# A change to a kernel

A Trainium2 kernel in raw Bass for eight cores. Each change is traced through the code before it is run; then its result is given, and at the end why.

## The inputs

From the reference program:

~~~python
D_MODEL = 1024
BATCH = 4
SEQ = 4096
DEPTH = 1
PLE_DIM = 256
HEAD_DIM = 64
DILATED_CFG = ((128, 1), (512, 4), (2048, 16))
N_GROUPS = 3
HEADS_PER_GROUP = 8
ATT_HEADS = N_GROUPS * HEADS_PER_GROUP
ATT_QKV = ATT_HEADS * HEAD_DIM
ATT_OUT = HEADS_PER_GROUP * HEAD_DIM
ROT_DIM = HEAD_DIM // 4
ROPE_THETA = 500000.0
GLA_HEADS = 4
GLA_DK = 128
GLA_DV = 256
GLA_KEY = GLA_HEADS * GLA_DK
GLA_VAL = GLA_HEADS * GLA_DV
GLA_GATE_RANK = 16
GLA_TAU = 16.0
GLA_CHUNK = 64
EPS = 1e-6
IN_SPLITS = (ATT_QKV, ATT_QKV, ATT_QKV, ATT_OUT,
             GLA_KEY, GLA_KEY, GLA_VAL, GLA_GATE_RANK, GLA_VAL,
             D_MODEL, D_MODEL)
IN_COLS = sum(IN_SPLITS)
def setup_inputs(seed: int = 0) -> dict:
    key = jax.random.key(seed)
    ks = jax.random.split(key, 18)
    f32 = jnp.float32
    def nrm(k, shape, fan_in):
        return jax.random.normal(k, shape, f32) * (fan_in ** -0.5)
    def gain(k, shape):
        return 1.0 + 0.1 * jax.random.normal(k, shape, f32)
    return {
        "x": jax.random.normal(ks[0], (BATCH, SEQ, D_MODEL), f32),
        "p": jax.random.normal(ks[1], (DEPTH, BATCH, SEQ, PLE_DIM), f32),
        "positions": jnp.broadcast_to(jnp.arange(SEQ, dtype=jnp.int32), (BATCH, SEQ)),
        "norm_g": gain(ks[2], (DEPTH, D_MODEL)),
        "w_in": nrm(ks[3], (DEPTH, D_MODEL, IN_COLS), D_MODEL),
        "qk_norm_q": gain(ks[4], (DEPTH, HEAD_DIM)),
        "qk_norm_k": gain(ks[5], (DEPTH, HEAD_DIM)),
        "gla_gate_w2": nrm(ks[6], (DEPTH, GLA_GATE_RANK, GLA_KEY), GLA_GATE_RANK),
        "gla_gate_b": 0.1 * jax.random.normal(ks[7], (DEPTH, GLA_KEY), f32),
        "gla_norm_g": gain(ks[8], (DEPTH, GLA_DV)),
        "w_att_proj": nrm(ks[9], (DEPTH, ATT_OUT, D_MODEL), ATT_OUT),
        "w_gla_proj": nrm(ks[10], (DEPTH, GLA_VAL, D_MODEL), GLA_VAL),
        "w_out": nrm(ks[11], (DEPTH, D_MODEL, D_MODEL), D_MODEL),
        "ple_norm_g": gain(ks[12], (DEPTH, D_MODEL)),
        "w_ple_gate": nrm(ks[13], (DEPTH, D_MODEL, D_MODEL), D_MODEL),
        "w_ple": nrm(ks[14], (DEPTH, PLE_DIM, D_MODEL), PLE_DIM),
    }
~~~

## The kernel

This version passes the check below. Parts that the changes do not touch are left out, as marked.

~~~python
import numpy as np
import ml_dtypes
import concourse.bass as bass
import concourse.mybir as mybir
from concourse.bass_utils import run_bass_kernel_spmd
F32 = mybir.dt.float32
BF16 = mybir.dt.bfloat16
I32 = mybir.dt.int32
AF = mybir.ActivationFunctionType
ALU = mybir.AluOpType
AX = mybir.AxisListType
NPBF = ml_dtypes.bfloat16
D = 1024
T = 2048
NT = T // 128
# ... lines 16 to 41 left out
        self.J = B - 16 // d
# ... lines 43 to 88 left out
class Memory:
    def __init__(self, nc):
# ... lines 91 to 94 left out
        self.banks = [nc.alloc_psum_tensor("bank%d" % i, [128, 512], F32).ap() for i in range(8)]
        self.bankb = [b.bitcast(BF16) for b in self.banks]
    def dram(self, nc):
        def din(name, shape, dt):
            return nc.dram_tensor(name, list(shape), dt, kind="ExternalInput").ap()
# ... lines 100 to 121 left out
        self.scru = nc.dram_tensor("scru", [T, D], BF16, kind="Internal").ap()
        self.scr = {4: nc.dram_tensor("scr4", [T, 520], BF16, kind="Internal").ap(),
                    16: nc.dram_tensor("scr16", [T, 520], BF16, kind="Internal").ap()}
# ... lines 125 to 136 left out
        self.ident = self.cbf[:, 0:128]
# ... lines 138 to 153 left out
        self.pTb = [self.alloc("pTb", [128, T], BF16)]
# ... lines 155 to 188 left out
    def sbuf_gla(self, tables, base):
# ... lines 190 to 193 left out
        self.ktT = [second[:, 8192 + k * 512:8192 + (k + 1) * 512] for k in range(8)]
# ... lines 195 to 202 left out
        self.ek = self.ring("ek", 2, [128, 512], F32)
        self.glr = self.alloc("glr", [128, 512], BF16)
        self.w2s = self.alloc("w2s", [128, 512], BF16)
        self.ktk4 = self.ring("ktk", 2, [128, 4, 4, 128], BF16)
# ... lines 207 to 209 left out
        qt = self.alloc("qtT", [128, 8, 4, 128], BF16)
        self.qtT = [qt[:, k] for k in range(8)]
        self.xn = [qt[:, 2 * k:2 * k + 2].rearrange("p a i t -> p (a i t)") for k in (2, 3)]
        late = self.alloc("late", [128, 2, 1024], BF16)
        self.U = self.alloc("U", [128, 4, 256], F32)
        vg = self.alloc("vg", [128, 2, 1024], BF16)
        am = self.alloc("am", [128, 2, 512], BF16)
        ubst = self.alloc("ubst", [128, 2, 8, 128], BF16)
        ubb = self.alloc("ubb", [128, 2, 1024], BF16)
        self.dec = self.alloc("dec", [128, 4, 16], F32)
        self.ss1 = self.alloc("ssx", [128, 32], F32)
        self.nr = self.ring("nr", 5, [128, 4], F32)
        self.ss3 = self.alloc("ss", [128, 4], F32)
        self.Sb = [late[:, k] for k in range(2)]
        self.vg = [vg[:, k] for k in range(2)]
# ... lines 225 to 231 stand in the diff
        self.kd = [[k[:, i] for i in range(4)] for k in self.kd4]
        self.xt += [ubst.rearrange("p a c t -> p (a c t)").bitcast(F32), self.U.rearrange("p h e -> p (h e)")]
# ... lines 234 to 251 left out
        self.ubT = self.hTh.rearrange("p c t -> p (c t)").rearrange("p (j c t) -> p j c t", c=8, t=128)
        self.top = base
        self.wfc = self.ring("wfc", 3, [128, 28, 128], BF16)
        self.sg = self.ring("sg", 2, [128, 512], F32)
# ... lines 256 to 268 left out
    def sbuf_final(self, base, limit):
        first = self.hTo.rearrange("p c t -> p (c t)").bitcast(F32)
        second = self.hTh.rearrange("p c t -> p (c t)").bitcast(F32)
        self.x1 = [(first if J < 8 else second)[:, (J % 8) * 1024:(J % 8 + 1) * 1024] for J in range(NT)]
# ... lines 273 to 275 left out
        self.xnT = [(third if J < 8 else fourth)[:, (J % 8) * 1024:(J % 8 + 1) * 1024].rearrange("p (c t) -> p c t", t=128)
                    for J in range(NT)]
        self.o5 = self.ring("of", 2, [128, D], F32)
        self.xn5 = self.ring("xm", 2, [128, D], BF16)
# ... lines 280 to 284 left out
        self.ss5 = self.alloc("ss", [128, NT], F32)
        self.sg5 = self.xt5[0:2]
# ... lines 287 to 290 left out
SIGNALS = (
    "cbf_in", "ngb_in", "w2_in", "const_b", "pos_in", "x_in0", "x_in1", "x_in2", "x_in3", "wgl_in", "wk_in0", "wk_in1", "wq_in", "wv_in", "w1_in", "w2_in0", "w2_in1", "w2_in2",
    "x_sq", "x_ln", "x_rs", "xn", "x_tr", "hT",
    "posf", "ang", "angstep", "angle", "table",
    "v_one", "k_mm", "v_mm", "q_mm", "k_free", "v_free", "q_free", "sqk", "sqq", "ssq", "lnv", "rs", "rt1", "rt2",
# ... lines 296 to 307 stand in the diff
    sp_attention(nc, m, s)
    sp_final(nc, m, s)
def sp_gla(nc, m, s):
    sp = nc.sync
    def x_load(t):
        j = X_ORDER[t]
        if t >= 4:
            sp.wait_ge(s["xn"], t - 3)
        sp.dma_start(out=m.xt[t % 4], in_=m.xs[j * 128:(j + 1) * 128, :]).then_inc(s["x_in%d" % (t % 4)], 16)
    for dst, src in ((m.w2rep, m.w2_d), (m.parts, m.parts_d), (m.gbT, m.gb_d)):
        sp.dma_start(out=dst, in_=src).then_inc(s["w2_in"], 16)
    x_load(0)
    x_load(1)
    sp.dma_start(out=m.cbf, in_=m.cbf_d).then_inc(s["cbf_in"], 16)
    sp.dma_start(out=m.ngb, in_=m.ng_d).then_inc(s["ngb_in"], 16)
    x_load(2)
    x_load(3)
    sp.wait_ge(s["wk_in0"], 32)
    for t in range(4, 8):
        x_load(t)
    for dst, src in ((m.trif, m.trif_d), (m.gqb, m.gq_d), (m.gkb, m.gk_d), (m.gqk, m.gqk_d), (m.gnb, m.gn_d)):
# ... lines 329 to 334 stand in the diff
    sp.dma_start(out=m.invt, in_=m.invf).then_inc(s["pos_in"], 16)
def sp_attention(nc, m, s):
    sp = nc.sync
    last = GRP[2][0]
    for i, a, b, c, e in iterations():
        if b is not None and b.d == 1 and not b.halo:
            if b.J == 0:
                for k in range(3):
                    sp.wait_ge(s["st_out%d" % k], 16 * len(range(k, 32, 3)))
            if b.J >= 3:
                sp.wait_ge(s["pv"], 4 * (32 + b.J - 3) + 4)
            for nat, dd in ((m.nat4, 4), (m.nat16, 16)):
                sp.dma_start(out=nat[b.J % 3].rearrange("p b e -> p (b e)"),
                             in_=m.scr[dd][b.J * 128:(b.J + 1) * 128, :]).then_inc(s["nat_in%d" % (b.J % 3)], 16)
        if a is not None and a.d == 1 and not a.halo:
            if a.J == 0:
                sp.wait_ge(s["k_mm"], last.n + 1)
# ... lines 352 to 359 stand in the diff
            row0 = (512 * c.J + c.r) if c.d == 4 else c.r
            sp.dma_start(out=m.scr[c.d][row0:row0 + 127 * c.d + 1:c.d, :],
                         in_=m.ost[c.m % 3].rearrange("p b e -> p (b e)")).then_inc(s["st_out%d" % (c.m % 3)], 16)
FC_PART = ((4, 0), (8, 4), (8, 12), (8, 20))
def sp_final(nc, m, s):
# ... lines 365 to 374 stand in the diff
    pe_z(nc, m, s)
    pe_merge(nc, m, s)
    pe_final(nc, m, s)
def hT_wait(eng, s, n):
    eng.wait_ge(s["hT"], n)
def attn_project(nc, m, s, b, tile, col, done):
    pe = nc.tensor
    W = m.wbuf[b.gidx % 2][:, :, col:col + 512]
# ... lines 383 to 385 left out
    for c in range(8):
        mm = pe.matmul(m.banks[tile % 3], lhsT=m.hsrc(b.L0, 128, b.d, c), rhs=W[:, c, :], start=(c == 0), stop=(c == 7))
    mm.then_inc(s[done], 1)
def pe_attention(nc, m, s):
    pe = nc.tensor
    def transposes(b):
        pvw = m.bankb[3].rearrange("p (w c t) -> p w c t", w=2, t=128)
        if b.n >= 1:
            pe.wait_ge(s["kT"], b.n)
        if b.m >= 1:
            pe.wait_ge(s["qT"], b.m)
        if b.d == 1 and b.J >= 3:
            pe.wait_ge(s["ua"], b.J - 2)
        pe.wait_ge(s["rot"], b.n + 1)
        for w in range(1 if b.halo else 2):
            flat = m.kqn[b.n % 3][:, w].rearrange("p h e -> p (h e)")
            for c in range(4):
                t = pe.transpose(out=pvw[:, w, c, :], in_=flat[:, c * 128:(c + 1) * 128], identity=m.ident)
        t.then_inc(s["tr"], 1)
    def out_transposes(e):
        pvt = m.bankb[3][:, 0:512].rearrange("p (c t) -> p c t", t=128)
        flat = m.uab[e.J % 2].rearrange("p h e -> p (h e)")
        pe.wait_ge(s["uab"], 2 * e.J + 2)
        last = GRP[2][min(e.J + 3, 16)]
        pe.wait_ge(s["kT"], last.n + 1)
        pe.wait_ge(s["qT"], last.m + 1)
        if e.J >= 1:
            pe.wait_ge(s["ua"], e.J)
        for k in range(4):
            t = pe.transpose(out=pvt[:, k, :], in_=flat[:, k * 128:(k + 1) * 128], identity=m.ident)
        t.then_inc(s["ua_tr"], 1)
    def scores(b, st):
# ... lines 418 to 428 left out
        for pi in range(2):
            hp = 2 * st + pi
            for kk, kt in ((0, pkT), (1, kT)):
# ... lines 432 to 435 left out
                mm = pe.matmul(yb[:, reg], lhsT=kt[64:128, hp, :], rhs=qT[64:128, hp, :], start=False, stop=end,
                               skip_group_check=True)
        mm.then_inc(s["scores"], 1)
    def others(b, st):
        J = b.J
# ... lines 441 to 446 left out
        pe.matmul(out, lhsT=m.ident, rhs=m.nat4[J % 3][:, st, :], start=True, stop=False, skip_group_check=True)
        pe.matmul(out, lhsT=m.ident, rhs=m.nat16[J % 3][:, st, :], start=False, stop=False, skip_group_check=True)
    def pv(b, st, which):
        e = 4 * b.m + 2 * st + which
        V, pV, PT = m.V[b.n % 7], m.V[(b.n - 1) % 7], m.PT[e % 4]
        bank = m.banks[6 + st]
# ... lines 453 to 457 left out
        for pi in range(2):
            h = 2 * (2 * st + pi) + which
            reg = bank[:, (h % 4) * 65:(h % 4) * 65 + 65]
            pe.matmul(reg, lhsT=PT[:, (2 * pi) * 128:(2 * pi + 1) * 128], rhs=pV[:, h, :], start=(b.d != 1), stop=False,
                      skip_group_check=True)
# ... lines 463 to 479 stand in the diff
        if i in GROUP_START[1:3]:
            pe.wait_ge(s["w2_in%d" % (GROUP_START.index(i) - 1)], 96)
# ... lines 482 to 487 left out
        if e is not None:
            out_transposes(e)
# ... lines 490 to 497 left out
        if c is not None:
            if c.d == 1:
                others(c, 1)
            pv(c, 1, 0)
# ... lines 502 to 509 stand in the diff
                pe.wait_ge(s["k_free"], NB)
                pe.wait_ge(s["v_free"], NB)
# ... lines 512 to 516 left out
def unit_tile(u):
    return (u // 4) % 2 * 4 + u % 4
def pe_gla(nc, m, s):
    pe = nc.tensor
    pe.wait_ge(s["cbf_in"], 16)
    def x_transposes(t):
        pe.wait_ge(s["xn"], t + 1)
        if t >= 26:
            pe.wait_ge(s["hT"], t)
        elif t >= 2:
            pe.wait_ge(s["hT"], t - 1)
        pv = m.bankb[x_bank(t)].rearrange("p (c t) -> p c t", t=128)
        for c in range(8):
# ... lines 530 to 536 stand in the diff
        for c in range(8):
            mm = pe.matmul(bank, lhsT=m.Wglr[:, c, :], rhs=hs[c], start=(c == 0), stop=(c == 7))
        mm.then_inc(s["glr_ps"], 1)
    def logits(u):
# ... lines 541 to 544 left out
        if u >= 21:
            pe.wait_ge(s["qtT"], u - 16)
        pe.matmul(m.banks[0], lhsT=m.w2s[:, h * 128:(h + 1) * 128], rhs=m.glr, start=True, stop=True).then_inc(
            s["lgt_ps"], 1)
    def k_proj(u):
        h = u % 4
        bank = m.banks[(1, 3)[u % 2] if u < 16 else 1]
# ... lines 552 to 561 left out
        for c in range(8):
            mm = pe.matmul(bank, lhsT=m.Wkg[:, c, h * 128:(h + 1) * 128], rhs=hs[c], start=(c == 0), stop=(c == 7))
        mm.then_inc(s["k_ps"], 1)
    def q_proj(u):
        h = u % 4
        bank = m.banks[3 if u < 20 else 0]
        if 17 <= u < 20:
            pe.wait_ge(s["qtT"], u - 16)
        if u == 16:
            pe.wait_ge(s["ktT"], 16)
# ... lines 572 to 574 left out
        hs = unit_tokens(m, u)
        for c in range(8):
# ... lines 577 to 591 stand in the diff
        t.then_inc(s["kt_ps"], 1)
    def halo_rows(c):
        if c == 0:
            pe.wait_ge(s["ktk"], 16)
            pe.wait_ge(s["hT"], 26)
        if c >= 2:
            pe.wait_ge(s["gt"], c - 1)
        for k in range(16):
            it, i = 3 - k // 4, k % 4
            mm = pe.matmul(m.banks[6 + c % 2], lhsT=m.xg[k][:, c * 128:(c + 1) * 128], rhs=m.kd[it][i],
                           start=(k == 0), stop=(k == 15))
        mm.then_inc(s["gt_ps"], 1)
    def halo_state(c):
        pe.wait_ge(s["gt"], c + 1)
# ... lines 606 to 608 left out
        for h in range(4):
            mm = pe.matmul(m.banks[4 + h // 2][:, (h % 2) * 256:(h % 2 + 1) * 256], lhsT=m.GT[c % 2][:, h * 128:(h + 1) * 128],
# ... lines 611 to 613 left out
    def values(j):
        for half in range(2):
# ... lines 616 to 620 left out
            for c in range(8):
                mm = pe.matmul(m.banks[3 + half], lhsT=m.hTo[:, c, j * 128:(j + 1) * 128],
                               rhs=m.Wvg[:, c, half * 512:(half + 1) * 512], start=(c == 0), stop=(c == 7))
            mm.then_inc(s["v_ps"], 1)
    def inner(j):
        n, i = j // 4, j % 4
        pe.wait_ge(s["qtT"], 4 * n + 4)
        pe.wait_ge(s["ktT"], 16 + 4 * n + 4)
        if j == 0:
            pe.wait_ge(s["sb0"], 2)
        else:
            pe.wait_ge(s["am"], j)
        for h in range(4):
            u = 16 + 4 * n + h
            mm = pe.matmul(m.banks[5][:, h * 128:(h + 1) * 128], lhsT=m.ktT[unit_tile(u)][:, i * 128:(i + 1) * 128],
                           rhs=m.qtT[unit_tile(u)][:, i, :], start=True, stop=True)
# ... lines 637 to 643 stand in the diff
                h = 2 * hp + hh
                mm = pe.matmul(m.banks[3 + hp][:, hh * 256:(hh + 1) * 256], lhsT=m.ktk[4 * (n % 2) + i][:, h, :],
                               rhs=m.vg[j % 2][:, h * 256:(h + 1) * 256], start=True, stop=True)
            mm.then_inc(s["kv_ps"], 1)
    def outputs(j):
        n, i = j // 4, j % 4
        pe.wait_ge(s["am"], j + 1)
        pe.wait_ge(s["vg"], 2 * j + 2)
        for hp in range(2):
            if j == 0:
                pe.wait_ge(s["gt"], 8)
            else:
                pe.wait_ge(s["ubb"], 4 * (j - 1) + 2 * hp + 2)
            for hh in range(2):
# ... lines 658 to 660 left out
                if j >= 1:
                    pe.wait_ge(s["Sb"], 4 * (j - 1) + h + 1)
                pe.matmul(reg, lhsT=m.qtT[unit_tile(u)][:, i, :], rhs=m.Sb[(j + 1) % 2][:, h * 256:(h + 1) * 256],
                          start=True, stop=False)
# ... lines 665 to 682 stand in the diff
    gate_rows(0, m.banks[4])
    k_proj(0)
    pe.wait_ge(s["w2part"], 7)
    logits(0)
    for u in range(16):
# ... lines 688 to 694 left out
        if u >= 1:
            k_transposes(u - 1)
        for t in X_STEPS[1 + u]:
            x_transposes(t)
    for x in range(4):
# ... lines 700 to 702 left out
        if x == 0:
            k_proj(u)
            k_transposes(15)
# ... lines 706 to 712 stand in the diff
            halo_state(2 * x - 1)
        halo_rows(2 * x + 1)
        if X_STEPS[17 + x]:
            x_transposes(X_STEPS[17 + x][1])
# ... lines 717 to 735 stand in the diff
            k_proj(u)
        if j == 12:
            pe.wait_ge(s["w1_in"], 96)
            pe.wait_ge(s["qtT"], 16)
            pe.wait_ge(s["ef"], 32)
            attn_project(nc, m, s, ALLB[0], ALLB[0].kt, 512, "k_mm")
        if j == 14:
            pe.wait_ge(s["ktT"], 32)
            attn_project(nc, m, s, ALLB[0], ALLB[0].vt, 1024, "v_mm")
# ... lines 745 to 757 stand in the diff
    tg, which, fc = Z_TILES[k]
    W = m.Wzg if which == "g" else m.Wza
    if k >= 8:
        pe.wait_ge(s["sz"], k - 7)
    for c in range(8):
        mm = pe.matmul(m.banks[k % 8], lhsT=W[:, c, fc * 128:(fc + 1) * 128],
                       rhs=m.hTo[:, c, tg * 512:(tg + 1) * 512], start=(c == 0), stop=(c == 7))
    mm.then_inc(s["z_ps"], 1)
# ... lines 766 to 772 left out
def pe_merge(nc, m, s):
    pe = nc.tensor
    for it in range(32):
# ... lines 776 to 783 left out
        B = [m.banks[(4 * it + k) % 8] for k in range(4)]
        for p, (poff, nk, goff) in enumerate(((0, 4, 4), (12, 8, 20))):
# ... lines 786 to 798 left out
            for c in range(8):
                mm = pe.matmul(B[2 * p + 1], lhsT=wt[:, goff + c, :], rhs=m.hTo[:, c, tok], start=(c == 0), stop=(c == 7))
            mm.then_inc(s["y_ps"], 1)
def pe_final(nc, m, s):
# ... lines 803 to 805 left out
    pe.wait_ge(s["sg"], 62)
    def out_proj(J):
        if J % 4 == 0:
            pe.wait_ge(s["yT"], 29 + J // 4)
        for half in range(2):
            if J >= 2:
                pe.wait_ge(s["x1"], 2 * (J - 2) + half + 1)
            for c in range(8):
# ... lines 814 to 855 stand in the diff
def act_program(nc, m, s):
    act_gla(nc, m, s)
# ... lines 858 to 863 left out
def act_turns(nc, m, s, lo, hi):
# ... lines 865 to 872 left out
    for i, a, b, c, e in iterations():
        if not lo <= i < hi:
            continue
        if i == 0:
            act.wait_ge(s["kv_ps"], 30)
            act.wait_ge(s["qtT"], 16)
# ... lines 879 to 885 stand in the diff
        if own_before is not None:
            inverse_root(own_before.n + own_before.m + 1)
# ... lines 888 to 920 left out
def act_gla(nc, m, s):
# ... lines 922 to 933 left out
        for k, dst in enumerate((m.sinT, m.cosT)):
# ... lines 935 to 940 left out
    def gate(u):
        ef = m.ef[u % 2]
        act.wait_ge(s["lgt_ps"], u + 1)
        if u >= 2:
            act.wait_ge(s["ek"], u - 1)
        if u >= 18:
            act.wait_ge(s["qtT"], u - 17)
            act.wait_ge(s["dec"], u - 17)
        if u == 0:
            act.wait_ge(s["negb"], 1)
        act.activation(out=ef, in_=m.banks[0], func=AF.Exp, scale=-1.0, bias=m.negb[:, u % 4:u % 4 + 1]).then_inc(s["ef"], 1)
        act.wait_ge(s["ef"], u + 1)
        act.activation(out=ef, in_=ef, func=AF.Ln, bias=1.0).then_inc(s["sp"], 1)
# ... lines 954 to 975 left out
    def values(j):
        for half in range(2):
# ... lines 978 to 981 left out
            act.activation(out=m.vg[j % 2][:, half * 512:(half + 1) * 512], in_=m.banks[3 + half], func=AF.Copy).then_inc(
                s["vg"], 1)
    def states(j):
        for h in range(4):
            act.wait_ge(s["U"], 4 * j + h + 1)
            act.wait_ge(s["dec"], 4 * (j // 4) + h + 1)
            if j >= 1:
                act.wait_ge(s["o_ps"], 2 * (j - 1) + h // 2 + 1)
            act.activation(out=m.Sb[j % 2][:, h * 256:(h + 1) * 256], in_=m.U[:, h, :], func=AF.Copy,
                           scale=m.dec[:, h, j:j + 1]).then_inc(s["Sb"], 1)
    def norms(j):
        for h in range(4):
            act.wait_ge(s["o_ps"], 2 * j + h // 2 + 1)
            if h == 0 and j >= 1:
                act.wait_ge(s["ubb"], 4 * j)
# ... lines 997 to 1003 stand in the diff
        act.activation(out=m.ss3, in_=m.ss3, func=AF.Ln, scale=1.0 / 256, bias=EPS).then_inc(s["oln"], 1)
        act.wait_ge(s["oln"], j + 1)
        act.activation(out=m.ss3, in_=m.ss3, func=AF.Exp, scale=-0.5).then_inc(s["ors"], 1)
# ... lines 1007 to 1009 left out
    gate(0)
    stats(4)
    stats(5)
    for u in range(16):
        decays(u)
        gate(u + 1)
# ... lines 1016 to 1028 left out
    for half in range(2):
# ... lines 1030 to 1055 left out
def act_merge(nc, m, s):
# ... lines 1057 to 1059 left out
    for it in range(32):
        for p in range(2):
# ... lines 1062 to 1064 left out
            act.activation(out=m.sg[p], in_=m.banks[(4 * it + 2 * p + 1) % 8], func=AF.Sigmoid).then_inc(s["sg"], 1)
def act_final(nc, m, s):
# ... lines 1067 to 1069 left out
    def stats(J):
        col = m.ss5[:, J:J + 1]
        act.wait_ge(s["x1"], 2 * J + 2)
        if J >= 1:
            act.wait_ge(s["f_sq"], J)
# ... lines 1075 to 1100 stand in the diff
    dve_attention(nc, m, s)
    dve_z(nc, m, s)
    dve_merge(nc, m, s)
    dve_final(nc, m, s)
def dve_positions(nc, m, s):
# ... lines 1106 to 1109 left out
    v.tensor_tensor(out=m.ang, in0=m.posf.to_broadcast([128, NB, 8]), in1=m.invt.unsqueeze(1).to_broadcast([128, NB, 8]),
                    op=ALU.mult).then_inc(s["ang"], 1)
# ... lines 1112 to 1129 left out
def dve_tables(nc, m, s):
    v = nc.vector
    v.tensor_tensor(out=m.gprod, in0=m.gqk[:, 0:1], in1=m.gqk[:, 1:2], op=ALU.mult).then_inc(s["gprod"], 1)
    v.wait_ge(s["table"], 2)
    for w, gain in enumerate((m.gkb, m.gqb)):
        for half in range(2):
            here = slice(8 * half, 8 * half + 8)
            there = slice(8 - 8 * half, 16 - 8 * half)
            v.tensor_tensor(out=m.cosg[:, :, w, here], in0=m.cosT, in1=gain[:, here].unsqueeze(1).to_broadcast([128, NB, 8]),
                            op=ALU.mult)
            x = v.scalar_tensor_tensor(out=m.sing[:, :, w, here], in0=m.sinT, scalar=-1.0 if half == 0 else 1.0,
                                       in1=gain[:, there].unsqueeze(1).to_broadcast([128, NB, 8]), op0=ALU.mult, op1=ALU.mult)
    x.then_inc(s["gtab"], 1)
def dve_attention(nc, m, s):
# ... lines 1144 to 1153 stand in the diff
        if n_tile >= 2:
            v.wait_ge(s["lnv"], n_tile - 1)
        v.tensor_reduce(out=m.ssq[x], in_=m.sqs[x].rearrange("p (h e) -> p h e", e=64), axis=AX.X, op=ALU.add).then_inc(
            s["ssq"], 1)
    def norm_tile(n_tile, tile, n, w, done):
        bank = m.banks[tile % 3].rearrange("p (h e) -> p h e", e=64)
# ... lines 1160 to 1166 left out
        v.tensor_tensor(out=m.t16[n % 2][:, w], in0=bank[:, :, 0:16], in1=m.rs[x].to_broadcast([128, 8, 16]), op=ALU.mult)
        v.tensor_tensor(out=m.kqn[n % 3][:, w, :, 16:64], in0=bank[:, :, 16:64], in1=m.rs[x].to_broadcast([128, 8, 48]),
# ... lines 1169 to 1188 left out
        J = c.J
# ... lines 1190 to 1199 left out
    for i, a, b, c, e in iterations():
# ... lines 1201 to 1226 left out
        if e is not None:
            v.wait_ge(s["ua_tr"], e.J + 1)
            pvt = m.bankb[3][:, 0:512].rearrange("p (c t) -> p c t", t=128)
# ... lines 1230 to 1235 left out
        elif c is not None:
            merged(c, 0)
        if a is not None:
# ... lines 1239 to 1247 stand in the diff
def dve_gla(nc, m, s):
    v = nc.vector
    v.memset(m.rmask, 1.0).then_inc(s["g_zero"], 1)
    v.memset(m.nr[0], 0.0).then_inc(s["g_zero"], 1)
    v.wait_ge(s["g_zero"], 2)
    v.memset(m.rmask[:, 0:512:128], 0.0).then_inc(s["g_zero"], 1)
    def weight_parts():
        high = m.ek[0].bitcast(BF16)[:, 0:512]
        mid = m.ek[1].bitcast(BF16)[:, 0:512]
        v.wait_ge(s["w2_in"], 48)
        v.tensor_scalar(out=m.negb, in0=m.gbT, scalar1=-1.0, scalar2=None, op0=ALU.mult).then_inc(s["negb"], 1)
# ... lines 1259 to 1288 left out
    def rows(t):
        v.wait_ge(s["x_tr"], t + 1)
        v.tensor_copy(out=m.hT_of(t), in_=m.bankb[x_bank(t)].rearrange("p (c t) -> p c t", t=128)).then_inc(s["hT"], 1)
    def sums(u):
        ef, h = m.ef[u % 2], u % 4
        v.wait_ge(s["sp"], u + 1)
        if u < 16:
            v.tensor_tensor_scan(out=ef, data0=ef, data1=ef, initial=0.0, op0=ALU.add, op1=ALU.max).then_inc(s["cum"], 1)
            v.wait_ge(s["cum"], u + 1)
            if u >= 4:
                v.wait_ge(s["nr"], u - 3)
            v.scalar_tensor_tensor(out=m.nr[u // 4 + 1][:, h:h + 1], in0=ef[:, 511:512], scalar=-1.0 / 16,
                                   in1=m.nr[u // 4][:, h:h + 1], op0=ALU.mult, op1=ALU.add).then_inc(s["nr"], 1)
        else:
            v.tensor_tensor_scan(out=ef, data0=m.rmask, data1=ef, initial=0.0, op0=ALU.mult, op1=ALU.add).then_inc(s["cum"], 1)
    def keys(u):
# ... lines 1305 to 1312 stand in the diff
    def queries(u):
        bank = m.banks[3 if u < 20 else 0]
        v.wait_ge(s["q_ps"], u - 15)
        v.wait_ge(s["eq"], u - 15)
        if u >= 24:
            v.wait_ge(s["o_ps"], 2 * (4 * ((u - 24) // 4) + 4))
        if u == 20:
            v.wait_ge(s["x_tr"], 32)
        v.scalar_tensor_tensor(out=m.qtT[unit_tile(u)], in0=bank.rearrange("p (i t) -> p i t", t=128), scalar=128.0 ** -0.5,
# ... lines 1322 to 1338 stand in the diff
            v.wait_ge(s["o_ps"], 2 * (j - 1))
        v.tensor_tensor(out=m.am[j % 2], in0=m.banks[5].rearrange("p (h t) -> p h t", t=128),
                        in1=m.trif.unsqueeze(1).to_broadcast([128, 4, 128]), op=ALU.mult).then_inc(s["am"], 1)
    def states(j):
        for h in range(4):
            if h % 2 == 0:
                v.wait_ge(s["kv_ps"], 2 * j + h // 2 + 1)
            kv = m.banks[3 + h // 2][:, (h % 2) * 256:(h % 2 + 1) * 256]
            if j == 0:
                v.wait_ge(s["u0"], 2)
                v.tensor_tensor(out=m.U[:, h, :], in0=m.U[:, h, :], in1=kv, op=ALU.add).then_inc(s["U"], 1)
            else:
                v.wait_ge(s["U"], 4 * (j - 1) + h + 1)
                if j <= 15:
                    v.wait_ge(s["Sb"], 4 * (j - 1) + h + 1)
                v.scalar_tensor_tensor(out=m.U[:, h, :], in0=m.U[:, h, :], scalar=m.dec[:, h, j - 1:j], in1=kv,
                                       op0=ALU.mult, op1=ALU.add).then_inc(s["U"], 1)
# ... lines 1356 to 1372 stand in the diff
                  in_=m.Wgl.unsqueeze(2).to_broadcast([128, 8, 8, 16])).then_inc(s["wglr"], 1)
    v.wait_ge(s["ngb_in"], 16)
# ... lines 1375 to 1397 left out
    for x in range(4):
# ... lines 1399 to 1401 left out
        if x == 0:
            keys(u)
            key_rows(15)
        for t in X_STEPS[17 + x][:1]:
            rows(t)
        if x >= 1:
            keys(u)
# ... lines 1409 to 1419 stand in the diff
            s["u0"], 1)
    v.wait_ge(s["const_b"], 80)
    for j in range(16):
# ... lines 1423 to 1432 stand in the diff
        if j < 12:
            sums(u)
# ... lines 1435 to 1444 left out
        if j == 13:
            dve_angles(nc, m, s, 1)
# ... lines 1447 to 1453 stand in the diff
    v.wait_ge(s["u_in"], 256)
    for k, (tg, which, fc) in enumerate(Z_TILES):
        v.wait_ge(s["sz"], k + 1)
        if which == "g":
            dst = m.ubtok(fc, tg)
            v.tensor_tensor(out=dst, in0=dst, in1=m.sz[k % 2].rearrange("p (k t) -> p k t", t=128), op=ALU.mult).then_inc(
                s["z_out"], 1)
        else:
            dst = m.uaT[:, fc, tg * 512:(tg + 1) * 512]
            v.tensor_tensor(out=dst, in0=dst, in1=m.sz[k % 2], op=ALU.mult).then_inc(s["z_out"], 1)
def dve_merge(nc, m, s):
# ... lines 1465 to 1467 left out
    for it in range(32):
        fc, tg = it // 4, it % 4
        B = [m.banks[(4 * it + k) % 8] for k in range(4)]
# ... lines 1471 to 1473 left out
        v.tensor_tensor(out=m.y1[it % 2], in0=B[0], in1=m.sg[0], op=ALU.mult).then_inc(s["y1"], 1)
        v.wait_ge(s["sg"], 2 * it + 2)
        v.tensor_tensor(out=m.sg[1], in0=B[2], in1=m.sg[1], op=ALU.mult).then_inc(s["y2"], 1)
        v.wait_ge(s["y1"], it + 1)
        v.wait_ge(s["y2"], it + 1)
        v.tensor_tensor(out=m.yT[:, fc, tg * 512:(tg + 1) * 512], in0=m.y1[it % 2], in1=m.sg[1], op=ALU.add).then_inc(
            s["yT"], 1)
def dve_final(nc, m, s):
# ... lines 1482 to 1485 left out
    def normed(J):
        col = m.ss5[:, J:J + 1]
        v.wait_ge(s["f_root"], J + 1)
# ... lines 1489 to 1495 stand in the diff
        for half in range(2):
            hc = slice(half * 512, (half + 1) * 512)
            v.wait_ge(s["o_mm"], 2 * J + half + 1)
            v.wait_ge(s["xr_in%d" % (J % 3)], 16 * (J // 3 + 1))
            v.tensor_tensor(out=m.x1[J][:, hc], in0=m.banks[2 * (J % 2) + half], in1=m.xt5[J % 3][:, hc],
                            op=ALU.add).then_inc(s["x1"], 1)
        if J >= 1:
            normed(J - 1)
    v.wait_ge(s["x1"], 32)
    normed(15)
    for J in range(NT):
        for half in range(2):
            hc = slice(half * 512, (half + 1) * 512)
# ... lines 1509 to 1515 stand in the diff
            v.tensor_tensor(out=m.o5[J % 2][:, hc], in0=sg, in1=m.x1[J][:, hc], op=ALU.add).then_inc(s["of"], 1)
def pool_program(nc, m, s):
# ... lines 1518 to 1523 left out
def pool_gla(nc, m, s):
# ... lines 1525 to 1530 left out
    for k in range(2):
        pool.wait_ge(s["k_ps"], 2 * k + 1)
        pool.dma_start(out=m.Wqg[:, 4 * k:4 * k + 4, :], in_=columns(m, 4 * k, 4 * k + 4, C_QG, 512)).then_inc(s["wq_in"], 16)
    for k in range(4):
        pool.wait_ge(s["k_ps"], 2 * k + 5)
        c, col = 4 * (k % 2), 512 * (k // 2)
        pool.dma_start(out=m.Wvg[:, c:c + 4, col:col + 512], in_=columns(m, c, c + 4, C_VG + col, 512)).then_inc(s["wv_in"], 16)
    pool.wait_ge(s["gt_ps"], 8)
    for j in range(16):
        if j < 6:
            pool.wait_ge(s["v_ps"], 2 * j + 2)
# ... lines 1542 to 1550 stand in the diff
    pool = nc.gpsimd
    pool.wait_ge(s["o_ps"], 32)
# ... lines 1553 to 1596 left out
    for J in range(NT):
# ... lines 1598 to 1611 left out
def _host_consts(hf):
    p = np.arange(128)
    kp, qp = p[:, None], p[None, :]
    ident = np.eye(128, dtype=np.float32)
# ... lines 1616 to 1628 left out
    half = 8
# ... lines 1630 to 1650 left out
    for core in range(8):
# ... lines 1652 to 1678 left out
    for core in range(8):
# ... lines 1680 to 1682 left out
~~~

## The check

Each version is built for the chip and then run in the instruction-level simulator with its race detector on. The run must end, and the outputs must be finite and agree with the reference within bounds. A version can fail by a data race, a semaphore race, a deadlock, NaN or inf, wrong values, a read of memory that it has not written, or a refusal by the build. The simulator fills memory that was never written with NaN and refuses most reads of bytes that still belong to an earlier tile. The race detector takes semaphore waits and drains, with what follows from them, as order. Queue order serves between TensorE's matmuls and transposes, except in the row-tile case below; on another engine it does not order a compute instruction's write after an earlier compute instruction's read, whatever the distance. It also counts as data races, when nothing orders them, two engines on one PSUM bank and 32-partition quadrant, reads included; two matmuls from different row tiles of one tiling mode into one bank and quadrant; and two Pool instructions in which different Q7 cores both read or both write the same 16 partitions, the cores being counted from each operand's start partition. A wait on an engine's compute instruction covers its earlier compute instructions. Most reads of SBUF or PSUM bytes last written under another tensor's name are refused, padding included.

## Change 1, to the kernel above

~~~diff
--- before.py
+++ after.py
@@ -225,7 +225,6 @@
         self.ubb = [ubb[:, k] for k in range(2)]
         self.GT = [am[:, k] for k in range(2)]
         self.am = [g.rearrange("p (h t) -> p h t", t=128) for g in self.GT]
-        self.ubst = [ubst[:, k] for k in range(2)]
         self.ktk = [self.ktk4[k // 4][:, k % 4] for k in range(8)]
         flats = [x.rearrange("p a b -> p (a b)") for x in (late, ubb, vg)] + [self.ktk4[1].rearrange("p i h t -> p (i h t)")]
         self.kd4 = [x.rearrange("p (i f) -> p i f", f=512) for x in flats]
@@ -296,12 +295,12 @@
     "gtab", "rot", "tr", "kT", "qT", "scores", "ex", "pv", "pvA_out", "pvB_out", "rl", "uab", "ua_tr", "ua", "gprod",
     "st_out0", "st_out1", "st_out2", "nat_in0", "nat_in1", "nat_in2",
     "u_st0", "u_st1", "u_in", "g_zero", "w2part", "negb", "wglr", "glr_ps", "glr", "glrd", "glrb", "glrc", "lgt_ps", "ef",
-    "sp", "cum", "nr", "ek", "eq", "dec", "k_ps", "q_ps", "ktT", "qtT", "kt_ps", "ktk", "gt_ps", "gt", "s_ps", "u0", "sb0",
-    "U", "Sb", "v_ps", "vg", "att_ps", "am", "kv_ps", "o_ps", "osq", "oln", "ors", "ubb", "ub_ps", "ubT",
+    "sp", "cum", "nr", "ek", "eq", "dec", "k_ps", "q_ps", "ktT", "qtT", "kt_ps", "ktk", "kd_in0", "kd_in1", "kd_in2", "kd_in3", "gt_ps", "gt", "s_ps", "u0", "sb0",
+    "U", "Sb", "v_ps", "vg", "att_ps", "am", "kv_ps", "o_ps", "osq", "oln", "ors", "ubb",
     "z_ps", "sz", "z_out",
     "m_in0", "m_in1", "m_in2", "big_in", "png_in", "y_ps", "sg", "y1", "y2", "yT",
     "xr_in0", "xr_in1", "xr_in2", "o_mm", "x1", "f_sq", "f_root", "f_rec", "xm",
-    "f_tr", "xnT", "ple_mm", "pg_mm", "sg5", "sg5m", "of", "out_st0", "out_st1",
+    "xnT_in0", "xnT_in1", "ple_mm", "pg_mm", "sg5", "sg5m", "of", "out_st0", "out_st1",
 )
 def sp_program(nc, m, s):
     sp_gla(nc, m, s)
@@ -329,6 +328,16 @@
         sp.dma_start(out=dst, in_=src).then_inc(s["const_b"], 16)
     for t in range(8, 32):
         x_load(t)
+    for u in range(16, 32):
+        h = u % 4
+        sp.wait_ge(s["ktT"], u + 1)
+        if u >= 20:
+            sp.wait_ge(s["kd_in%d" % h], 16 * ((u - 16) // 4))
+        if u == 20:
+            sp.wait_ge(s["gt_ps"], 8)
+        if u >= 24:
+            sp.wait_ge(s["kv_ps"], 8 * ((u - 24) // 4) + 8)
+        sp.dma_start_transpose(out=m.ktk4[(u // 4) % 2][:, :, h, :], in_=m.ktT[unit_tile(u)]).then_inc(s["kd_in%d" % h], 16)
     sp.wait_ge(s["k_ps"], 32)
     sp.wait_ge(s["q_ps"], 16)
     sp.dma_start(out=m.posi, in_=m.posb).then_inc(s["pos_in"], 16)
@@ -352,8 +361,7 @@
                 sp.wait_ge(s["v_mm"], last.n + 1)
                 sp.wait_ge(s["u_st0"], 128)
                 sp.wait_ge(s["u_st1"], 128)
-            sp.dma_start(out=m.ubT[:, a.J].rearrange("p c t -> p (c t)"),
-                         in_=m.scru[a.J * 128:(a.J + 1) * 128, :]).then_inc(s["u_in"], 16)
+            sp.dma_start_transpose(out=m.ubT[:, a.J], in_=m.scru[a.J * 128:(a.J + 1) * 128, :]).then_inc(s["u_in"], 16)
         if c is not None and c.d != 1:
             sp.wait_ge(s["pvA_out"], c.m + 1)
             sp.wait_ge(s["pvB_out"], c.m + 1)
@@ -365,10 +373,17 @@
     sp = nc.sync
     sp.wait_ge(s["z_ps"], 48)
     sp.dma_start(out=m.pngb, in_=m.png_d).then_inc(s["png_in"], 16)
+    def normed_columns(J):
+        sp.wait_ge(s["xm"], J + 1)
+        sp.dma_start_transpose(out=m.xnT[J], in_=m.xn5[J % 2]).then_inc(s["xnT_in%d" % (J % 2)], 16)
     for J in range(NT):
         if J >= 3:
             sp.wait_ge(s["x1"], 2 * (J - 2))
         sp.dma_start(out=m.xt5[J % 3], in_=m.xs[T + J * 128:T + (J + 1) * 128, :]).then_inc(s["xr_in%d" % (J % 3)], 16)
+        if J >= 4:
+            normed_columns(J - 4)
+    for J in range(NT - 4, NT):
+        normed_columns(J)
 def pe_program(nc, m, s):
     pe_gla(nc, m, s)
     pe_attention(nc, m, s)
@@ -463,17 +478,7 @@
             mm = pe.matmul(reg, lhsT=PT[:, (2 * pi + 1) * 128:(2 * pi + 2) * 128], rhs=V[:, h, :], start=False, stop=True,
                            skip_group_check=True)
         mm.then_inc(s["pv"], 1)
-    def gla_last():
-        pe.wait_ge(s["ubb"], 64)
-        pe.wait_ge(s["vg"], 32)
-        pe.wait_ge(s["U"], 60)
-        uv = m.bankb[3].rearrange("p (c t) -> p c t", t=128)
-        for c in range(8):
-            t = pe.transpose(out=uv[:, c, :], in_=m.ubb[1][:, c * 128:(c + 1) * 128], identity=m.ident)
-        t.then_inc(s["ub_ps"], 1)
     for i, a, b, c, e in iterations():
-        if i == 2:
-            pe.wait_ge(s["ubT"], 16)
         if i == 3:
             pe.wait_ge(s["v_one"], 7)
             pe.wait_ge(s["am"], 16)
@@ -502,8 +507,6 @@
             pv(c, 1, 1)
         if a is not None and not a.halo:
             attn_project(nc, m, s, a, a.qt, 0, "q_mm")
-        if i == 1:
-            gla_last()
         if NB <= i < NB + 3:
             if i == NB:
                 pe.wait_ge(s["w2_in2"], 96)
@@ -530,7 +533,7 @@
             x = pe.transpose(out=pv[:, c, :], in_=m.xn_of(t)[:, c * 128:(c + 1) * 128], identity=m.ident)
         x.then_inc(s["x_tr"], 1)
     def gate_rows(g, bank):
-        if g >= 6:
+        if g >= 5:
             pe.wait_ge(s["ktT"], 4 * g)
         hT_wait(pe, s, min(4 * g + 4, 32))
         hs = unit_tokens(m, 4 * g)
@@ -577,15 +580,10 @@
             mm = pe.matmul(bank, lhsT=m.Wqg[:, c, h * 128:(h + 1) * 128], rhs=hs[c], start=(c == 0), stop=(c == 7))
         mm.then_inc(s["q_ps"], 1)
     def k_transposes(u):
-        bank = (2, 5)[u % 2] if u < 16 else 2
-        tv = m.bankb[bank][:, 0:512].rearrange("p (i t) -> p i t", t=128)
+        tv = m.bankb[(2, 5)[u % 2]][:, 0:512].rearrange("p (i t) -> p i t", t=128)
         pe.wait_ge(s["ktT"], u + 1)
-        if u >= 17:
-            pe.wait_ge(s["ktk"], u)
-        elif u >= 2:
+        if u >= 2:
             pe.wait_ge(s["ktk"], u - 1)
-        if 16 <= u < 20:
-            pe.wait_ge(s["hT"], min(30 + 2 * (u - 16), 32))
         src = m.ktT[unit_tile(u)]
         for i in range(4):
             t = pe.transpose(out=tv[:, i, :], in_=src[:, i * 128:(i + 1) * 128], identity=m.ident)
@@ -637,7 +635,9 @@
         mm.then_inc(s["att_ps"], 1)
     def state_sum(j):
         n, i = j // 4, j % 4
-        pe.wait_ge(s["ktk"], 16 + 4 * n + 4)
+        if i == 0:
+            for h in range(4):
+                pe.wait_ge(s["kd_in%d" % h], 16 * (n + 1))
         for hp in range(2):
             pe.wait_ge(s["vg"], 2 * j + hp + 1)
             for hh in range(2):
@@ -665,18 +665,6 @@
                 mm = pe.matmul(reg, lhsT=m.am[j % 2][:, h, :], rhs=m.vg[j % 2][:, h * 256:(h + 1) * 256],
                                start=False, stop=True)
             mm.then_inc(s["o_ps"], 1)
-    def out_transposes(j):
-        pe.wait_ge(s["ubb"], 4 * j + 4)
-        pe.wait_ge(s["ktk"], min(20 + j + 1, 32))
-        if j == 14:
-            pe.wait_ge(s["vg"], 32)
-            pe.wait_ge(s["U"], 60)
-        elif j >= 1:
-            pe.wait_ge(s["ubT"], j)
-        uv = m.bankb[4 if j == 14 else 2].rearrange("p (c t) -> p c t", t=128)
-        for c in range(8):
-            t = pe.transpose(out=uv[:, c, :], in_=m.ubb[j % 2][:, c * 128:(c + 1) * 128], identity=m.ident)
-        t.then_inc(s["ub_ps"], 1)
     for t in X_STEPS[0]:
         x_transposes(t)
     pe.wait_ge(s["wglr"], 1)
@@ -706,7 +694,7 @@
             q_proj(u)
         halo_rows(2 * x)
         if X_STEPS[17 + x]:
-            pe.wait_ge(s["ktk"], 16 + max(0, x - 1))
+            pe.wait_ge(s["ktk"], 16)
             x_transposes(X_STEPS[17 + x][0])
         if x >= 1:
             k_proj(u)
@@ -717,19 +705,12 @@
         if x >= 1:
             q_proj(u)
         halo_state(2 * x)
-        if x >= 1:
-            k_transposes(u - 1)
     halo_state(7)
-    k_transposes(19)
     for j in range(16):
         u = 20 + j
         if j < 12 and j % 4 == 0:
             gate_rows(5 + j // 4, m.banks[1])
         values(j)
-        if 1 <= j < 13:
-            if j >= 2:
-                pe.wait_ge(s["ubT"], j - 1)
-            k_transposes(u - 1)
         inner(j)
         if j < 12:
             logits(u)
@@ -745,13 +726,10 @@
         if j < 15:
             state_sum(j)
         if j == 15:
-            pe.wait_ge(s["ubT"], 14)
             attn_project(nc, m, s, ALLB[1], ALLB[1].kt, 512, "k_mm")
         outputs(j)
         if j < 12:
             q_proj(u)
-        if j >= 1:
-            out_transposes(j - 1)
 Z_TILES = [(tg, which, fc) for tg in range(4) for which, n in (("g", 8), ("a", 4)) for fc in range(n)]
 def z_product(nc, m, s, k):
     pe = nc.tensor
@@ -814,42 +792,29 @@
                 mm = pe.matmul(m.banks[2 * (J % 2) + half], lhsT=m.yT[:, c, J * 128:(J + 1) * 128],
                                rhs=m.Wo[:, c, half * 512:(half + 1) * 512], start=(c == 0), stop=(c == 7))
             mm.then_inc(s["o_mm"], 1)
-    def transposes(J):
-        pe.wait_ge(s["xm"], J + 1)
-        if J >= 2:
-            pe.wait_ge(s["xnT"], J - 1)
-        tv = m.bankb[4 + J % 2].rearrange("p (c t) -> p c t", t=128)
-        for c in range(8):
-            t = pe.transpose(out=tv[:, c, :], in_=m.xn5[J % 2][:, c * 128:(c + 1) * 128], identity=m.ident)
-        t.then_inc(s["f_tr"], 1)
     def ple(J):
         for half in range(2):
             if J >= 2:
                 pe.wait_ge(s["sg5m"], 2 * (J - 2) + half + 1)
             for c in range(2):
-                mm = pe.matmul(m.banks[4 * (J % 2) + half], lhsT=m.pTb[c][:, J * 128:(J + 1) * 128],
+                mm = pe.matmul(m.banks[4 * (1 - J % 2) + half], lhsT=m.pTb[c][:, J * 128:(J + 1) * 128],
                                rhs=m.Wpl[:, c, half * 512:(half + 1) * 512], start=(c == 0), stop=(c == 1))
             mm.then_inc(s["ple_mm"], 1)
     def gate(J):
-        pe.wait_ge(s["xnT"], J + 1)
+        pe.wait_ge(s["xnT_in%d" % (J % 2)], 16 * (J // 2 + 1))
         for half in range(2):
             if J >= 2:
                 pe.wait_ge(s["sg5"], 2 * (J - 2) + half + 1)
             for c in range(8):
-                mm = pe.matmul(m.banks[4 * (J % 2) + 2 + half], lhsT=m.xnT[J][:, c, :],
+                mm = pe.matmul(m.banks[4 * (1 - J % 2) + 2 + half], lhsT=m.xnT[J][:, c, :],
                                rhs=m.Wpg[:, c, half * 512:(half + 1) * 512], start=(c == 0), stop=(c == 7))
             mm.then_inc(s["pg_mm"], 1)
     for J in range(NT):
         out_proj(J)
-        if J >= 2:
-            transposes(J - 2)
-    pe.wait_ge(s["x1"], 30)
+    pe.wait_ge(s["x1"], 28)
     ple(0)
-    transposes(14)
+    gate(0)
     pe.wait_ge(s["x1"], 32)
-    gate(0)
-    transposes(15)
-    pe.wait_ge(s["xnT"], 16)
     for J in range(1, NT):
         ple(J)
         gate(J)
@@ -879,7 +844,7 @@
             act.wait_ge(s["gtab"], 1)
         own_before = ALLB[i - 1] if 1 <= i <= NB and not ALLB[i - 1].halo else None
         if i == 3:
-            act.wait_ge(s["ubT"], 16)
+            act.wait_ge(s["u_st0"], 128)
             act.wait_ge(s["u_st1"], 128)
         if c is not None:
             act_exp(nc, m, s, c, 0)
@@ -997,7 +962,7 @@
             if 4 * j + h >= 1:
                 act.wait_ge(s["osq"], 4 * j + h)
             if h == 0 and j >= 2:
-                act.wait_ge(s["ub_ps"], j - 1)
+                act.wait_ge(s["u_st%d" % (j % 2)], 16 * (j // 2))
             act.activation(out=m.ubb[j % 2][:, h * 256:(h + 1) * 256], in_=m.banks[6 + h // 2][:, (h % 2) * 256:(h % 2 + 1) * 256], func=AF.Square,
                            accum_out=m.ss3[:, h:h + 1]).then_inc(s["osq"], 1)
         act.wait_ge(s["osq"], 4 * j + 4)
@@ -1075,26 +1040,17 @@
         act.activation(out=m.junk5, in_=m.x1[J], func=AF.Square, accum_out=col).then_inc(s["f_sq"], 1)
         act.wait_ge(s["f_sq"], J + 1)
         act.activation(out=col, in_=col, func=AF.Sqrt, scale=1.0 / D, bias=EPS).then_inc(s["f_root"], 1)
-    def transposed(J):
-        act.wait_ge(s["f_tr"], J + 1)
-        tv = m.bankb[4 + J % 2].rearrange("p (c t) -> p c t", t=128)
-        act.activation(out=m.xnT[J], in_=tv, func=AF.Copy).then_inc(s["xnT"], 1)
     def gate(J):
         for half in range(2):
             hc = slice(half * 512, (half + 1) * 512)
             act.wait_ge(s["pg_mm"], 2 * J + half + 1)
             if J >= 2:
                 act.wait_ge(s["of"], 2 * (J - 2) + half + 1)
-            act.activation(out=m.sg5[J % 2][:, hc], in_=m.banks[4 * (J % 2) + 2 + half], func=AF.Sigmoid).then_inc(s["sg5"], 1)
+            act.activation(out=m.sg5[J % 2][:, hc], in_=m.banks[4 * (1 - J % 2) + 2 + half], func=AF.Sigmoid).then_inc(s["sg5"], 1)
     for J in range(NT):
         stats(J)
-        if J >= 2:
-            transposed(J - 2)
-    transposed(14)
     act.wait_ge(s["x1"], 32)
-    gate(0)
-    transposed(15)
-    for J in range(1, NT):
+    for J in range(NT):
         gate(J)
 def dve_program(nc, m, s):
     dve_gla(nc, m, s)
@@ -1144,10 +1100,6 @@
     dve_turns(nc, m, s, 1, NB + 4)
 def dve_turns(nc, m, s, lo, hi):
     v = nc.vector
-    def gla_last():
-        v.wait_ge(s["ub_ps"], 16)
-        v.wait_ge(s["u_st1"], 112)
-        v.tensor_copy(out=m.ubst[1], in_=m.bankb[3].rearrange("p (c t) -> p c t", t=128)).then_inc(s["ubT"], 1)
     def sums(n_tile, sq_sem, sq_count):
         x = n_tile % 2
         v.wait_ge(s[sq_sem], sq_count)
@@ -1239,9 +1191,8 @@
             norm_tile(a.n + a.m, a.kt, a.n, 0, "k_free")
             if a.halo:
                 rotary(a)
-        if i == 1:
-            gla_last()
         if i == 2:
+            v.wait_ge(s["u_st0"], 128)
             v.wait_ge(s["u_st1"], 128)
         if c is not None and c.d == 1:
             merged(c, 1)
@@ -1305,8 +1256,10 @@
         bank = m.banks[(1, 3)[u % 2] if u < 16 else 1]
         v.wait_ge(s["k_ps"], u + 1)
         v.wait_ge(s["ek"], u + 1)
-        if u >= 8:
+        if 8 <= u < 24:
             v.wait_ge(s["kt_ps"], u - 7)
+        if u >= 24:
+            v.wait_ge(s["kd_in%d" % (u % 4)], 16 * ((u - 24) // 4 + 1))
         if u >= 24:
             v.wait_ge(s["att_ps"], 4 * ((u - 24) // 4) + 4)
         v.tensor_tensor(out=m.ktT[unit_tile(u)], in0=bank, in1=m.ek[u % 2], op=ALU.mult).then_inc(s["ktT"], 1)
@@ -1322,17 +1275,10 @@
                                in1=m.ef[u % 2].rearrange("p (i t) -> p i t", t=128), op0=ALU.mult, op1=ALU.mult).then_inc(
             s["qtT"], 1)
     def key_rows(u):
-        bank = (2, 5)[u % 2] if u < 16 else 2
         h = u % 4
-        tv = m.bankb[bank][:, 0:512].rearrange("p (i t) -> p i t", t=128)
+        tv = m.bankb[(2, 5)[u % 2]][:, 0:512].rearrange("p (i t) -> p i t", t=128)
         v.wait_ge(s["kt_ps"], u + 1)
-        if u < 16:
-            dst = m.kd4[u // 4][:, :, h * 128:(h + 1) * 128]
-        else:
-            dst = m.ktk4[(u // 4) % 2][:, :, h, :]
-        if u >= 24:
-            v.wait_ge(s["kv_ps"], 2 * (4 * ((u - 24) // 4) + 4))
-        v.tensor_copy(out=dst, in_=tv).then_inc(s["ktk"], 1)
+        v.tensor_copy(out=m.kd4[u // 4][:, :, h * 128:(h + 1) * 128], in_=tv).then_inc(s["ktk"], 1)
     def band(j):
         v.wait_ge(s["att_ps"], j + 1)
         if j >= 2:
@@ -1356,17 +1302,11 @@
     def out_norm(j):
         v.wait_ge(s["ors"], j + 1)
         if j >= 2:
-            v.wait_ge(s["ub_ps"], j - 1)
+            v.wait_ge(s["u_st%d" % (j % 2)], 16 * (j // 2))
         for h in range(4):
             v.scalar_tensor_tensor(out=m.ubb[j % 2][:, h * 256:(h + 1) * 256],
                                    in0=m.banks[6 + h // 2][:, (h % 2) * 256:(h % 2 + 1) * 256],
                                    scalar=m.ss3[:, h:h + 1], in1=m.gnb, op0=ALU.mult, op1=ALU.mult).then_inc(s["ubb"], 1)
-    def out_rows(j):
-        v.wait_ge(s["ub_ps"], j + 1)
-        if j >= 2:
-            v.wait_ge(s["u_st%d" % (j % 2)], 16 * (j // 2))
-        uv = m.bankb[4 if j == 14 else 2].rearrange("p (c t) -> p c t", t=128)
-        v.tensor_copy(out=m.ubst[j % 2], in_=uv).then_inc(s["ubT"], 1)
     weight_parts()
     v.wait_ge(s["wgl_in"], 16)
     v.tensor_copy(out=m.Wglr.rearrange("p c (r n) -> p c r n", n=16),
@@ -1409,11 +1349,8 @@
         for t in X_STEPS[17 + x][1:]:
             rows(t)
         queries(u)
-        if x >= 1:
-            key_rows(u - 1)
         for t in X_STEPS[18 + x]:
             normalise(t)
-    key_rows(19)
     for half in range(2):
         v.wait_ge(s["s_ps"], 8)
         v.tensor_copy(out=m.U[:, 2 * half:2 * half + 2, :], in_=m.banks[4 + half].rearrange("p (h e) -> p h e", e=256)).then_inc(
@@ -1423,10 +1360,6 @@
         u = 20 + j
         if j < 12 and j % 4 == 0:
             gate_parts(5 + j // 4, m.banks[1])
-        if j >= 2:
-            out_rows(j - 2)
-        if 1 <= j < 13:
-            key_rows(u - 1)
         if j >= 1:
             out_norm(j - 1)
         band(j)
@@ -1447,7 +1380,6 @@
         if j == 14:
             dve_tables(nc, m, s)
     out_norm(15)
-    out_rows(14)
 def dve_z(nc, m, s):
     v = nc.vector
     v.wait_ge(s["ua"], 16)
@@ -1489,7 +1421,7 @@
         v.reciprocal(out=col, in_=col).then_inc(s["f_rec"], 1)
         v.wait_ge(s["f_rec"], J + 1)
         if J >= 2:
-            v.wait_ge(s["f_tr"], J - 1)
+            v.wait_ge(s["xnT_in%d" % (J % 2)], 16 * (J // 2))
         v.scalar_tensor_tensor(out=m.xn5[J % 2], in0=m.x1[J], scalar=col, in1=m.pngb, op0=ALU.mult, op1=ALU.mult).then_inc(
             s["xm"], 1)
     for J in range(NT):
@@ -1509,7 +1441,7 @@
             sg = m.sg5[J % 2][:, hc]
             v.wait_ge(s["sg5"], 2 * J + half + 1)
             v.wait_ge(s["ple_mm"], 2 * J + half + 1)
-            v.tensor_tensor(out=sg, in0=m.banks[4 * (J % 2) + half], in1=sg, op=ALU.mult).then_inc(s["sg5m"], 1)
+            v.tensor_tensor(out=sg, in0=m.banks[4 * (1 - J % 2) + half], in1=sg, op=ALU.mult).then_inc(s["sg5m"], 1)
             v.wait_ge(s["sg5m"], 2 * J + half + 1)
             if J >= 2:
                 v.wait_ge(s["out_st%d" % (J % 2)], 16 * (J // 2))
@@ -1542,9 +1474,8 @@
             o, col = ((512, C_KA + 1024), (1024, C_VA + 1024), (0, C_QA + 1024))[j // 2]
             c = 4 * (j % 2)
             pool.dma_start(out=m.wbuf[0][:, c:c + 4, o:o + 512], in_=columns(m, c, c + 4, col, 512)).then_inc(s["w1_in"], 16)
-        pool.wait_ge(s["ubT"], j + 1)
-        pool.dma_start(out=m.scru[j * 128:(j + 1) * 128, :],
-                       in_=m.ubst[j % 2].rearrange("p c t -> p (c t)")).then_inc(s["u_st%d" % (j % 2)], 16)
+        pool.wait_ge(s["ubb"], 4 * j + 4)
+        pool.dma_start(out=m.scru[j * 128:(j + 1) * 128, :], in_=m.ubb[j % 2]).then_inc(s["u_st%d" % (j % 2)], 16)
         if j == 14:
             pool_ones(nc, m, s)
 def pool_attention(nc, m, s):
~~~

### Trace

1. The diff, hunk by hunk.
 - The `m.ubst` list goes. Its allocation stays and still backs `m.xt`.
 - Signals: `kd_in0..3`, `xnT_in0/1` are added; `ub_ps`, `ubT`, `f_tr`, `xnT` go.
 - `sp_gla`: 16 DMA transposes from `ktT` into `ktk4`.
 - `sp_attention`: the `ubT` load becomes a transpose out of `scru`.
 - `sp_final`: `normed_columns`, `xn5` to `xnT`.
 - PE attention: `gla_last` and the `ubT` wait at i==2 go.
 - PE GLA: `gate_rows` waits from g>=5; `k_transposes` only for u<16; `state_sum` waits on `kd_in`; `out_transposes` goes.
 - PE final: transposes go; ple/gate banks become `4 * (1 - J % 2)`.
 - ACT: `u_st` waits in `norms` and i==3; `transposed` goes; sigmoid banks swap.
 - DVE: `gla_last`, `out_rows` and late `key_rows` go; `keys`, `out_norm`, `normed` get DMA waits; a bank swap.
 - Pool stores `ubb[j % 2]` directly.

2. Layout of the key transposes. `ktT` is [128, 512], key dimension by token; out is `m.ktk4[(u // 4) % 2][:, :, h, :]`, [128, 4, 128]. The old path wrote `tv[:, i, :]`, the transpose of columns i*128 onward, into the same place. u=16 gives slot 0 and u=20 slot 1; `state_sum` reads `ktk[4 * (n % 2) + i]`, so n=0 is slot 0. The dtype is BF16, the destination SBUF, the issuer SP: the Trainium skill's DMA page allows these, with partitions a multiple of 16. Layout agrees.

3. Can `ktT` be overwritten under a transpose? u=24 reuses tile 0 of u=16: `kd_in0 >= 16`. u=28 reuses tile 4 of u=20: `16 * (4 // 4 + 1)` = 32. u=31 waits `kd_in3` 32, that of u=23. For u=16..23 the last reader was a PE transpose, up to `kt_ps >= 16`, which is the final count now. Covered.

4. Can `ktk4` be overwritten under `state_sum`? Slot 1 held `kd` for the halo; u=20 waits `gt_ps` 8, the end of `halo_rows`. u=24 waits `kv_ps` 8, which is `state_sum(3)`; u=28 waits 16, which is j=7. Each reader waits all four `kd_in` at i==0, 16*(n+1). Each semaphore has one transfer in flight, because u>=20 waits the earlier full count. No mixed increments.

5. Does SP deadlock here? At u=24 SP needs `kv_ps` 8, hence `kd_in` 16, issued at u=16..19. At u=28 it needs j=7, hence `kd_in` 32, issued at u=20..23. `keys(28)` needs a transfer issued several units before. The position loads come after ktT 32, reached around j=11, and their shown consumer `dve_angles(..., 1)` is at j==13. It moves forward.

6. Bank 2 and bank 1 after the removals. In the halo loop bank 2 carries no late key transposes, and `ktk` 16 covers `key_rows` of u<16. The tile for `ALLB[1].kt` at j==15 comes after `gate_rows(7)`, which waits hT 32, so row copies have left their banks. `gate_rows(5)` on bank 1 lost the order from `k_transposes(19)`, but g>=5 now waits ktT 20, the read by `keys(19)`. That closes.

7. Bank 3 at `values(0)`: did `k_transposes(19)` carry order for it? Its `ktk` 19 wait followed `queries(19)` on DVE, the last reader of bank 3. The new PE stream reaches `values(0)` with ktT 20 only from printed lines. `values` has its own waits in lines 616 to 620, left out, so whether one names `qtT` is not settled; other bank 3 users such as `q_proj` name it explicitly.

8. GLA output. `norms(j)` and `out_norm(j)` wait `u_st` parity j%2 for `16 * (j // 2)`: j=2 gives 16 and j=15 gives 112, exactly the store of j-2. Pool stores after `ubb` 4j+4. `scru` now holds natural rows, and the transpose gives `ubT[p, c, t]` = row t, column c*128+p, what `ubst` held. SP waits `u_st0` and `u_st1` 128 first; `u_in` still totals 16*16 = 256. The transposes are all on SP, hence one stream, which satisfies the Trainium skill's DMA page. Values hold.

9. What went with `gla_last`: vg 32, U 60 and ubb 64 for PE. `outputs(15)` itself waits vg 32 and Sb 60, and Sb 60 follows U 60. Bank 3 in `transposes` waits `rot`, a DVE count later than `out_norm(15)`; banks 6 and 7 follow `ex`, and ACT at i==3 waits `u_st1` 128, which follows ubb 64. PSUM order survives.

10. SBUF reuse of `ubb`: DVE waits both stores at i==2 and ACT at i==3. `pool_ones` at j==14 now follows ubb 60 instead of `ubT` 15, therefore may precede `outputs(15)`. ubb 60 implies o_ps 30 and, by PE order, kv_ps 30, so `ktk` is free; `vg[1]`, `am[1]` and `qtT` are still live. The body and the V addresses are left out. A possible race remains unproved.

11. Final stage, SP. DVE `normed(2)` waits `xnT_in0` 16; column 0 is issued at SP J=4 after load 4, which needs x1 4, already reached. In general `normed(J)` needs columns J-2, issued at J+2 after x1 2J; DVE is already past x1 of J+1. `normed(15)` needs column 13, in the tail after xm 14. The count 16*(J//2) equals the parity transfers before J; `gate(15)` waits 128. No cycle.

12. Final stage, banks. J=0 uses 4 to 7. Merge it=31 left these; `out_proj(12)` waits yT 32, which follows y1, y2 and sg 64, so every reader is done. J=1 uses 0 to 3 after x1 32. ACT and DVE carry the same swapped formula. J=2 returns to 4 to 7 behind `sg5m` and `sg5`. `sg5` overlays `xt5`, and ACT waits x1 32 before `gate(0)`. Closed.

13. Is `xnT` memory free when SP writes it? Column 0 waits xm 1, after `o_mm` for J=0, which follows all merge matmuls on PE. The views behind `third` and `fourth` are left out.

14. Weighing. No printed line shows a certain fault. The open places are unseen waits in `values` and `pool_ones`, a race being the likeliest failure. The riskiest new access is the key transpose into `ktk4`, closed by the `kv_ps` and `gt_ps` waits. The widened `gate_rows` wait suggests the carried orders were followed up. The forecast is a pass.

Verdict before the run: it passes the check (chance of passing: 66 in 100).

### Result

The version passed the check. It also gave the right result on a Trainium2 chip.

## Why change 1 passed

A near version failed with a data race:

~~~text
PsumBankConflict: PSUM bank conflict (core 0): PE WRITE(bank1) and the earlier DVE READ(bank1) both use PSUM bank 1, partitions 0-31, and nothing orders them: the earlier instruction is DVE instruction #166 and engine PE is only synchronized with DVE instructions through #165.
Prior Instruction I-13348 : DVE TensorTensor out=[dt.bfloat16@wbuf_17_59_set+9728:[[12288, 128], [1, 512]]] in=[dt.float32@bank1_set:[[512, 128], [1, 512]], dt.float32@ek_76_118_set:[[512, 128], [1, 512]]] op=AluOpType.mult  update:S[s_ktT]++1
[cut]
~~~

From that version to this one:

~~~diff
--- before.py
+++ after.py
@@ -534,5 +534,5 @@
         x.then_inc(s["x_tr"], 1)
     def gate_rows(g, bank):
-        if g >= 6:
+        if g >= 5:
             pe.wait_ge(s["ktT"], 4 * g)
         hT_wait(pe, s, min(4 * g + 4, 32))
~~~

The easiest break was PSUM bank 1 at `gate_rows(5, m.banks[1])`. `keys(19)` on DVE reads bank 1 (`(1, 3)[u % 2] if u < 16 else 1`). At j = 0 TensorE writes the same bank for group 5.

Before the change, `k_transposes(19)` stood between them and waited `ktT >= u + 1`, that is 20, the increment of `keys(19)`. The change deletes that call. This version replaces the order with `if g >= 5:` and `pe.wait_ge(s["ktT"], 4 * g)`, again 20.

The near version kept `g >= 6`, so group 5 had no such wait. Its message fits: PE writes bank 1, and DVE instruction #166 is a multiply that reads bank 1 and `ek`, writes `wbuf` at 9728 and increments `s_ktT`. Since 9728 = 8192 + 3 * 512, that is the offset of `ktT` tile 3 in `second`, whose definition is left out. Units 3, 11, 19 and 27 use that tile, and of these units 19 and 27 read bank 1. Both versions make `gate_rows(7)` wait `ktT` 28, which covers unit 27. The only added wait, `ktT` 20, covers unit 19 and not unit 27, so the read is that of `keys(19)`. PE was ordered through #165, one instruction short.

The rule comes from the check and the message: a PE write and a DVE read of one bank and quadrant need a semaphore order. The PSUM page of the Trainium skill describes the same collision on the chip.

The trace in hindsight. The forecast was right. Step 6 decided it: it named the order lost with `k_transposes(19)` and the new `ktT` 20 wait that restores it, which is the pair in the near version's message.

One reason in step 9 goes beyond the printed lines. `dve_attention` starts its turns at 1, so turn 0 on DVE lies in left-out lines of `dve_gla`, before `out_norm(15)`, and the first `rot` may not follow `out_norm(15)`. For bank 3 the waits of `outputs(15)`, `vg` 32 and `Sb` 60, which the step also names, give the order.

The pass settles, for this version, the doubts left open in steps 7 and 10: bank 3 at `values(0)` and `pool_ones` after `ubb` 60 raised no race. Both rested on left-out lines, as did the `third` and `fourth` views in step 13 and bank 2 for `ALLB[1].kt` in step 6. Step 14's inference from the widened wait was a guess about intent.

To carry over. When a change deletes PE work between a DVE read of a PSUM bank and the next PE write to it, list the waits deleted with it and check that the later write now waits for that read's own count or a count that follows it, including at the first index of a guarded wait.
